# A change to a kernel

A Trainium2 kernel in raw Bass. Each change is traced through the code before it is run; then its result is given, and at the end why.

## The inputs

From the reference program:

~~~python
D_MODEL = 2048
BATCH = 1
SEQ = 256
DEPTH = 1
N_MIXERS = 4
Q_BLOCK = 128
EPS = 1e-6
FOX_HEADS = 16
FOX_HEAD_DIM = D_MODEL // FOX_HEADS
LRU_WIDTH = 2688
LRU_BLOCKS = 16
LRU_BLOCK_DIM = LRU_WIDTH // LRU_BLOCKS
CONV_WIDTH = 4
LRU_C = 8.0
SB_HEADS = 16
SB_HEAD_DIM = D_MODEL // SB_HEADS
MLSTM_HEADS = 4
MLSTM_QK_DIM = D_MODEL // 2 // MLSTM_HEADS
MLSTM_V_DIM = D_MODEL // MLSTM_HEADS
MLSTM_CHUNK = 64
MLSTM_M_INIT = -1e30
D_FF = 4 * D_MODEL
N_ATT_HEADS = 8
HEAD_DIM = 128
ATT_WIDTH = N_ATT_HEADS * HEAD_DIM
MOBA_BLOCK = 256
MOBA_TOPK = 3
Q_CHUNK = 128
N_SGU_GROUPS = 8
SGU_GROUP_DIM = 128
SGU_WIDTH = N_SGU_GROUPS * SGU_GROUP_DIM
SGU_CHUNK = 128
IN_SPLITS = (ATT_WIDTH, ATT_WIDTH, ATT_WIDTH, ATT_WIDTH,
             SGU_WIDTH, SGU_WIDTH, SGU_WIDTH,
             D_MODEL, D_MODEL)
IN_WIDTH = 4 * ATT_WIDTH + 3 * SGU_WIDTH + 2 * D_MODEL
NEG_INF = -1e30
_drawn_inputs = setup_inputs
def setup_inputs(seed=0):
    out = dict(first_inputs(seed))
    for name, value in second_inputs(seed + 1).items():
        if name != "x":
            out[name + "_2"] = value
    return out
def setup_inputs(seed=0):
    import zlib
    import numpy as np
    out = dict(_drawn_inputs(seed))
    spreads = {}
    factors = {'norm_g_2': 8.0,
     'q_norm_g_2': 25.024,
     'k_norm_g_2': 26.042,
     'sgu_norm_g_2': 27.012,
     'b_spatial_2': 4.703}
    for name, (base, spread) in spreads.items():
        noise = np.random.default_rng([zlib.crc32(name.encode()), seed]).standard_normal(out[name].shape)
        drawn = base * np.exp(spread * noise) if base else spread * noise
        out[name] = __import__('jax').numpy.asarray(drawn.astype(out[name].dtype))
    for name, factor in factors.items():
        out[name] = (out[name] * factor).astype(out[name].dtype)
    return out
~~~

## The kernel

This version passes the check below. Parts that the changes do not touch are left out, as marked.

~~~python
import collections
from contextlib import ExitStack
import concourse.bass as bass
from concourse import mybir
ALU = mybir.AluOpType
ACT = mybir.ActivationFunctionType
AX = mybir.AxisListType
F32 = mybir.dt.float32
F32R = mybir.dt.float32r
P = 128
TOK = 256
NT = TOK // P
D = 2048
KT = D // P
# ... lines 15 to 18 left out
RING = 4
TILE_CHUNKS = 2
GROUP_CHUNKS = 8
GROUP_COLS = 512
WIDE_CHUNKS = 16
# ... lines 24 to 32 left out
OUT_WIDE = 2
# ... lines 34 to 51 left out
GROUPS_BEFORE = {"fox_v": 0, "fox_out": 4, "mlp_head": 8, "mlp": 10, "qkv": 19, "gates": 24, "proj_b": 32,
                 "proj_a": 36, "out": 40}
RES_ADDS = [(0, 0, 256), (0, 256, 512), (0, 512, 1024), (1, 0, 512), (1, 512, 1024), (0, 1024, 1536),
# ... lines 55 to 65 left out
def build(nc, stream, x, x_turned, fox_w_f, fox_b_f, norm_rows, norm_cols, w_spatial, b_spatial, head_cols, out):
    fox_scratch = nc.dram_tensor("cum_rows", (FOX_HEADS, TOK), F32, kind="Internal").ap()
    with ExitStack() as ctx:
        def sb(name, shape, dt=F32):
            return ctx.enter_context(nc.sbuf_tensor(name, shape, dt))
        def sem(name):
            return ctx.enter_context(nc.semaphore(name))
# ... lines 73 to 101 left out
        cols = sb("cols", [P, 3, KT])
# ... lines 103 to 119 left out
        group_sum = wide[:, 0:NT * D].rearrange("p (t n) -> p t n", t=NT)
# ... lines 121 to 153 left out
        h_part = [gate_flat[:, 2048 + n * 512:2560 + n * 512] for n in range(4)]
# ... lines 155 to 175 left out
        bank = [ctx.enter_context(nc.psum_tensor(f"bank{n}", [P, 512], F32)) for n in range(8)]
# ... lines 177 to 182 left out
        out_bank = [bank[2:6], [bank[0], bank[6], bank[7], bank[1]]]
# ... lines 184 to 203 left out
        chunk_done = sem("chunk_done")
        half_group_done = sem("half_group_done")
# ... lines 206 to 284 left out
        join_step = sem("join_step")
# ... lines 286 to 301 left out
        vb_sums = sem("vb_sums")
# ... lines 303 to 331 left out
        out_ready = sem("out_ready")
        stored = sem("stored")
        block = ctx.enter_context(nc.Block())
        @block.sync
        def _(sp):
            def load(c, slot):
                sp.dma_start(raw[:, slot, :],
# ... lines 339 to 341 left out
            def load_res(n):
                block_cols = slice(n * GROUP_COLS, (n + 1) * GROUP_COLS)
                sp.dma_start(res[:, :, block_cols], x_rows[:, :, block_cols]).then_inc(res_in[n], 16)
            def load_turned(n):
                k0, k1 = TURNED_BLOCKS[n]
                here = slice(4096 + k0 * TOK if n else 4080, 4096 + k1 * TOK)
                there = slice(16 + k0 * TOK if n else 0, 16 + k1 * TOK)
                sp.dma_start(gate_flat[:, here], x_turned[:, there]).then_inc(x_feat_in[n], 16)
            def load_half(c, half):
                half_cols = slice(half * GROUP_COLS, (half + 1) * GROUP_COLS)
                sp.dma_start(raw[:, c, half_cols], stream[c, :, half_cols]).then_inc(first_landed[2 * c + half], 16)
# ... lines 353 to 361 left out
            load(3, 3)
            load_turned(5)
            for j in range(1, 4):
                for slot in range(RING):
                    sp.wait_ge(lo_ready, j * RING + (slot + 1 - RING))
                    load(j * RING + slot, slot)
                    if (j, slot) in ((1, 0), (1, 1)):
                        load_turned(6 + slot)
                    if (j * RING + slot) in (6, 8, 10, 12):
                        load_res((j * RING + slot - 6) // 2)
            with sp.Fori(4, N_CHUNKS // RING) as j:
                for slot in range(RING):
                    sp.wait_ge(lo_ready, j * RING + (slot + 1 - RING))
                    load(j * RING + slot, slot)
# ... lines 376 to 386 stand in the diff
                pe.wait_ge(tile_taken[b], taken + 1)
                for half in range(TILE_CHUNKS):
                    pe.wait_ge(hi_ready, c + (half + 1))
                    for k in range(8):
                        pe.matmul(tile_sum[b][:, :], w_hi[:, slot + half, k * P:(k + 1) * P],
                                  h_both[:, 8 * half + k, :], start=half == 0 and k == 0, stop=False)
                for half in range(TILE_CHUNKS):
                    pe.wait_ge(lo_ready, c + (half + 1))
                    for k in range(8):
                        mm = pe.matmul(tile_sum[b][:, 0:TOK], w_lo[:, slot + half, k * P:(k + 1) * P],
                                       h_both[:, 8 * half + k, 0:TOK], start=False, stop=half == 1 and k == 7)
                    mm.then_inc(chunk_done, 1)
            def group_chunk(c, slot, j, dst, x_hi, x_lo, chunks=GROUP_CHUNKS, k0=0):
                pe.wait_ge(lo_ready, c + 1)
                last = j == chunks - 1
                steps = [(k, t) for k in range(2) for t in range(NT)]
                if last:
                    steps = [(k, t) for t in range(NT) for k in range(2)]
                for k, t in steps:
                    w = slice(k * GROUP_COLS, (k + 1) * GROUP_COLS)
                    tt = slice(t * P, (t + 1) * P)
                    parts = ((x_hi, w_hi), (x_lo, w_hi), (x_hi, w_lo))
                    for n, (xt, wt) in enumerate(parts):
                        mm = pe.matmul(dst[t][:, :], xt[:, k0 + 2 * j + k, tt], wt[:, slot, w],
                                       start=j == 0 and k == 0 and n == 0, stop=last and k == 1 and n == 2)
                    if last and k == 1 and t == 0:
                        mm.then_inc(half_group_done, 1)
                mm.then_inc(chunk_done, 1)
            def half_chunk(c, slot, j, dst, x_hi, x_lo, t, between={}):
                pe.wait_ge(lo_ready, c + 1)
                tt = slice(t * P, (t + 1) * P)
                for k in range(2):
                    if k in between:
                        between[k]()
                    w = slice(k * GROUP_COLS, (k + 1) * GROUP_COLS)
                    parts = ((x_hi, w_hi), (x_lo, w_hi), (x_hi, w_lo))
                    for n, (xt, wt) in enumerate(parts):
                        mm = pe.matmul(dst[t][:, :], xt[:, 2 * j + k, tt], wt[:, slot, w],
                                       start=j == 0 and k == 0 and n == 0,
                                       stop=j == GROUP_CHUNKS - 1 and k == 1 and n == 2)
                if t == 1:
                    mm.then_inc(chunk_done, 1)
                elif j == GROUP_CHUNKS - 1:
                    mm.then_inc(half_group_done, 1)
# ... lines 431 to 444 left out
            def opening_chunk(j):
                def products(k, xt, wt, first=False):
                    w = slice(k * GROUP_COLS, (k + 1) * GROUP_COLS)
                    for t in range(NT):
                        mm = pe.matmul(group_bank[0][t][:, :], xt[:, 2 * j + k, t * P:(t + 1) * P], wt[:, j % RING, w],
                                       start=first, stop=False)
                    return mm
                if j < HALVED_CHUNKS:
                    for k in range(2):
# ... lines 454 to 465 left out
                        mm = products(k, h_hi, w_lo)
                else:
# ... lines 468 to 473 left out
                    for k in range(2):
                        mm = products(k, h_hi, w_lo)
                mm.then_inc(chunk_done, 1)
# ... lines 477 to 484 left out
            def turn_step(norm, s):
# ... lines 486 to 489 left out
                for k in range(2):
                    for n, t in enumerate(tokens):
                        f0 = j * 256 + k * P
                        mm = pe.transpose(turn_cols(norm, s, k)[:, n * P:(n + 1) * P], res[:, t, f0:f0 + P],
                                          ident[:, :])
                mm.then_inc(xt_done, 1)
# ... lines 496 to 509 left out
            def first_groups(c, taken, norm, before={}):
                def h_in(s):
                    pe.wait_ge(h_ready, step_count(norm, s) + 1)
                def half_by_parts(j, t):
                    def products(xt, wt, first=False):
                        for k in range(2):
                            mm = pe.matmul(group_bank[0][t][:, :], xt[:, 2 * j + k, t * P:(t + 1) * P],
                                           wt[:, j, k * GROUP_COLS:(k + 1) * GROUP_COLS],
                                           start=first and k == 0, stop=False)
                        return mm
# ... lines 520 to 522 left out
                    if t == 0 and j == 3:
# ... lines 524 to 526 left out
                        mm = products(h_hi, w_lo)
                    else:
# ... lines 529 to 531 left out
                        mm = products(h_lo, w_hi)
                    if t == 1:
                        mm.then_inc(chunk_done, 1)
# ... lines 535 to 551 left out
            def scores(n):
# ... lines 553 to 555 left out
                pe.matmul(score[:, P:384], q_head[:, P:TOK], k_head[:, :], start=True,
                          stop=True).then_inc(s_done, 1)
            def turn_probs(n):
                pe.wait_ge(prob_ready, 2 * n + 2)
                for b in range(3):
                    mm = pe.transpose(turned[:, b * P:(b + 1) * P], prob[:, b * P:(b + 1) * P], ident[:, :])
                mm.then_inc(t_done, 1)
            def weigh_values(n):
# ... lines 564 to 567 left out
                pe.matmul(pv_sum[:, 0:TOK], v_head[:, 0, :], probT[:, 0:TOK], start=True, stop=False)
                pe.matmul(pv_sum[:, P:TOK], v_head[:, 1, :], probT[:, TOK:384], start=False,
# ... lines 570 to 573 left out
            for k in range(KT):
                mm = pe.matmul(turned[:, :], f_cols[:, k, :], h_both[:, k, :], start=k == 0, stop=k == KT - 1)
            mm.then_inc(f_done, 1)
            def rows_of_rstd(norm):
                pe.wait_ge(diag_ready, norm)
                for t in range(NT):
                    mm = pe.matmul(score[:, t * P:(t + 1) * P], ones[:, :], rstd_diag[:, t, :],
                                   start=True, stop=True)
                mm.then_inc(rows_done, 1)
            def turn_gates():
                pe.wait_ge(f_rows_ready, 2)
                for t in range(NT):
                    mm = pe.matmul(turned[:, 256 + 16 * t:272 + 16 * t], f_rows[:, t * P:(t + 1) * P], f_fold,
                                   start=True, stop=True)
                mm.then_inc(f_turned, 1)
# ... lines 589 to 592 left out
            for b in range(NT):
                pe.matmul(turned[0:FOX_HEADS, 0:TOK], f_log[:, b, :], tri[:, b, :], start=b == 0, stop=b == 1)
            pe.matmul(turned[:, 256:272], tri[:, 0, 0:P], f_log[:, 0, :], start=True, stop=True)
            pe.matmul(turned[:, 272:288], tri[:, 0, P:TOK], f_log[:, 0, :], start=True, stop=False)
            pe.matmul(turned[:, 272:288], tri[:, 1, P:TOK], f_log[:, 1, :], start=False,
# ... lines 598 to 624 left out
            def turn_head(g):
# ... lines 626 to 628 left out
                for b in range(2):
                    for q in range(2):
                        for t in range(NT):
                            f0 = g * GROUP_COLS + (2 * b + q) * P
                            mm = pe.transpose(bank[6 + b][:, q * TOK + t * P:q * TOK + (t + 1) * P],
                                              head_h[:, t, f0:f0 + P], ident[:, :])
                    mm.then_inc(head_turned, 1)
# ... lines 636 to 644 left out
                else:
                    pe.wait_ge(ff_ready, g * 16 + kt - 7)
            def cols_of(n):
                return slice(n * GROUP_COLS, (n + 1) * GROUP_COLS)
            def product(dst, x_parts, w_parts, start=False, stop=False):
                pe.matmul(dst[:, :], x_parts[0], w_parts[0], start=start, stop=False)
                pe.matmul(dst[:, :], x_parts[1], w_parts[0], start=False, stop=False)
                return pe.matmul(dst[:, :], x_parts[0], w_parts[1], start=False, stop=stop)
            def w_block(slot, n):
                return [part[:, slot, cols_of(n)] for part in (w_hi, w_lo)]
            def wide_chunk(c, j, kt, plain, x, bank_free={}, final=False):
                first, last = j == 0, j == WIDE_CHUNKS - 1
                pe.wait_ge(lo_ready, c + j + 1)
                for t in range(NT):
                    for n in range(2):
# ... lines 660 to 666 stand in the diff
                        mm.then_inc(half_group_done, 1)
                mm.then_inc(chunk_done, 1)
            def seven_products(c, j, q, w, plain, seven, x, forms, x_formed, pairs=SEVEN_PAIRS):
                kt = 2 * pairs[q]
                slot = j % RING
                first, last = q == 0, q == len(pairs) - 1
                def x_block(k, t):
                    return [part[:, kt + k, t * P:(t + 1) * P] for part in x]
                def x_form(f):
                    return [part[:, q, f, :] for part in (forms.x_hi, forms.x_lo)]
                def w_form(f):
                    return [part[:, f, :] for part in (forms.w_hi, forms.w_lo)]
                pe.wait_ge(lo_ready, c + j + 1)
                product(seven[0], x_block(0, 0), w_block(slot, 0), first, last)
                pe.wait_ge(x_form_ready, x_formed + q + 1)
                product(seven[1], x_form(0), w_block(slot, 1), first, last).then_inc(chunk_done, 1)
                pe.wait_ge(lo_ready, c + j + 2)
                product(plain[0], x_block(1, 0), w_block(slot + 1, 0))
                product(plain[1], x_form(3), w_block(slot + 1, 1)).then_inc(chunk_done, 1)
                pe.wait_ge(form_lo_ready, steps_before(w) + q + 1)
                product(seven[3], x_form(2), w_form(1), first, last)
                product(seven[2], x_form(1), w_form(0), first, last)
                product(plain[2], x_block(1, 1), w_form(2)).then_inc(forms_done, 1)
            def joined(w):
                pe.wait_ge(join_step, 8 * w + 2)
            def fifth_read(w):
                return lambda: pe.wait_ge(join_step, 8 * w + 4)
            def wide_group(g, n):
                c = FIRST["mlp"] + g * 64 + 32 + 16 * n
                w = 2 * g + n
                plain, seven = plain_bank[n], seven_bank[n]
# ... lines 698 to 701 left out
                for j in range(0, WIDE_CHUNKS, 2):
# ... lines 703 to 705 left out
                    if j in SEVEN_AT:
                        if w:
                            pe.wait_ge(join_step, 8 * w)
# ... lines 709 to 711 left out
                        seven_products(c, j, SEVEN_AT.index(j), w, plain, seven, (a_hi, a_lo), mlp_forms, STEPS * g)
                        continue
                    tiles_read = {2 + b: lambda b=b: pe.wait_ge(tile_taken[b], g * 8 + 21) for b in range(2)}
                    for k in range(2):
                        wide_chunk(c, j + k, 2 * pair + k, plain, (a_hi, a_lo),
                                   tiles_read if n == 0 else {3: fifth_read(w - 1)})
            def qkv_group(i):
                c = FIRST["qkv"] + 16 + 16 * i
                w = WIDE_GROUPS + i
                plain, seven = h_bank[i % 2], h_seven[i % 2]
# ... lines 722 to 725 left out
                for j in range(0, WIDE_CHUNKS, 2):
                    pair = PAIR_ORDER[j // 2]
                    if j in SEVEN_AT:
                        if i:
                            pe.wait_ge(join_step, 8 * w)
                        else:
                            pe.wait_ge(group_taken[1], 8)
                        seven_products(c, j, SEVEN_AT.index(j), w, plain, seven, (h_hi, h_lo), qkv_forms,
                                       STEPS * FF_GROUPS)
                        continue
                    for k in range(2):
                        wide_chunk(c, j + k, 2 * pair + k, plain, (h_hi, h_lo),
# ... lines 738 to 752 left out
            pe.wait_ge(join_step, 8 * WIDE_GROUPS)
# ... lines 754 to 762 left out
            with pe.Fori(0, 4) as i:
                for b in range(2):
                    pe.wait_ge(w_s_ready, 1)
                    pe.wait_ge(vb_head_ready, i * 2 + (b + 1))
                    for t in range(NT):
                        mm = pe.matmul(mix_bank[b][:, t * P:(t + 1) * P], vb_head[b][:, t, :], one(w_s, i * 2 + b),
                                       start=True, stop=True)
                    mm.then_inc(mix_done, 1)
# ... lines 771 to 776 left out
            def gate_head(h, b, taken, first):
# ... lines 778 to 780 left out
                for j in range(GROUP_CHUNKS):
                    group_chunk(c + j, j % RING, j, gate_bank[b], h_hi, h_lo)
                    if j == 1:
                        if not first:
                            weigh_values(n - 1)
                        pe.wait_ge(qk_norm_ready, h * 2 + 2)
                        for q in range(4):
                            mm = pe.transpose(turned[:, q * P:(q + 1) * P], qk_norm[:, q, :], ident[:, :])
                        mm.then_inc(qk_turned, 1)
# ... lines 790 to 792 left out
            pe.wait_ge(join_step, 8 * (WIDE_GROUPS + QKV_WIDE))
# ... lines 794 to 800 left out
            def turn_merged(n):
# ... lines 802 to 804 left out
                for b in range(2):
                    for q in range(2):
                        for t in range(NT):
                            f0 = (2 * b + q) * P
                            mm = pe.transpose(bank[6 + b][:, q * TOK + t * P:q * TOK + (t + 1) * P],
                                              merged[n % 2][:, t, f0:f0 + P], ident[:, :])
                    mm.then_inc(merged_turned, 1)
# ... lines 812 to 824 left out
            def out_group(i):
# ... lines 826 to 831 left out
                for j in range(0, WIDE_CHUNKS, 2):
# ... lines 833 to 835 left out
                    if j in OUT_AT[i]:
                        if i:
                            pe.wait_ge(out_ready, 4)
# ... lines 839 to 852 left out
        def _(act):
            def split(c, slot, lap):
                act.wait_ge(chunk_done, c + 1)
# ... lines 856 to 880 left out
            def fox_att_hi(n):
                act.wait_ge(pv_done, n + 1)
                nc.scalar.activation(one(a_hi, n), pv_sum[:, 0:TOK], ACT.Copy).then_inc(att_hi, 1)
# ... lines 884 to 886 left out
            act.dma_start(cols[:, :, :], norm_cols).then_inc(cols_in, 16)
# ... lines 888 to 901 left out
            def first_half(c, half):
                half_cols = slice(half * GROUP_COLS, (half + 1) * GROUP_COLS)
                act.wait_ge(first_landed[2 * c + half], 16)
# ... lines 905 to 966 left out
            def group_squares(c, g, n, sums, done):
                act.wait_ge(half_group_done, GROUPS_BEFORE["fox_out"] + n + 1)
                for t in range(NT):
                    if t == 1:
                        act.wait_ge(chunk_done, c + GROUP_CHUNKS)
# ... lines 972 to 1009 left out
            def fox_square(t):
                if t == 0:
                    act.wait_ge(half_group_done, GROUPS_BEFORE["fox_out"] + 4)
                else:
                    act.wait_ge(chunk_done, FIRST["fox_out"] + 32)
# ... lines 1015 to 1023 left out
            def keep_head(g):
# ... lines 1025 to 1029 left out
                for t in range(NT):
                    half = head_h[:, t, g * GROUP_COLS:(g + 1) * GROUP_COLS]
                    nc.scalar.activation(half, half, ACT.Square).then_inc(head_squared, 1)
# ... lines 1033 to 1079 left out
            def first_part(w, forms, seven):
# ... lines 1081 to 1083 left out
                if w == WIDE_GROUPS + QKV_WIDE + 1:
                    act.wait_ge(out_ready, 4)
                nc.scalar.activation(forms.part[0], seven[0][:, :], ACT.Copy).then_inc(form_hi_ready, 1)
            def wide_splits(g, n):
                c = FIRST["mlp"] + g * 64 + 32 + 16 * n
                w = 2 * g + n
                for j in range(WIDE_CHUNKS):
# ... lines 1091 to 1093 left out
            def scale_addends(w, t):
                for n in range(2):
                    block = 2 * t + n
                    act.wait_ge(join_step, 8 * w + block + 5)
                    nc.scalar.activation(addend[block], addend[block], ACT.Copy,
# ... lines 1099 to 1101 left out
            def ff_square(n, t):
# ... lines 1103 to 1109 left out
                nc.scalar.activation(junk, group_sum[:, t, n * GROUP_COLS:(n + 1) * GROUP_COLS],
# ... lines 1111 to 1157 left out
            def vb_in(n):
                act.wait_ge(rstd_ready, 3)
                for t in range(NT):
# ... lines 1161 to 1163 left out
                    if m >= 2:
                        act.wait_ge(vb_sums, m - 1)
# ... lines 1166 to 1192 left out
            def qkv_squares(i, block, half):
                t, n = divmod(block, 2)
                if half == 0:
                    act.wait_ge(join_step, 8 * (WIDE_GROUPS + i) + block + 5)
                    if 4 * i + block >= 2:
                        act.wait_ge(qkv_sq, 4 * i + block - 1)
                for head in range(2 * half, 2 * half + 2):
                    at = i * 8 + 4 * n + head
                    ins = nc.scalar.activation(gelu_a[:, n, head * P:(head + 1) * P],
                                               h_part[block][:, head * P:(head + 1) * P], ACT.Square,
                                               scale=rstd[:, t:t + 1], accum_out=head_sq[:, t, at:at + 1])
                if half == 1:
                    ins.then_inc(qkv_sq, 1)
            def qkv_scale(i, block):
                t, n = divmod(block, 2)
                act.wait_ge(join_step, 8 * (WIDE_GROUPS + i) + block + 5)
                start = i * 1024 + n * GROUP_COLS
                nc.scalar.activation(qkv[:, t, start:start + GROUP_COLS], h_part[block], ACT.Copy,
                                     scale=rstd[:, t:t + 1]).then_inc(qkv_in, 1)
            def qkv_part(i, at):
                block, piece = divmod(at, 3)
                if piece < 2:
                    qkv_squares(i, block, piece)
# ... lines 1216 to 1223 stand in the diff
                        for at in parts_after.get(j, ()):
                            qkv_part(i - 1, at)
            for block in range(4):
                qkv_scale(QKV_WIDE - 1, block)
            def uz_chunks(base, i, b):
                return (FIRST["sgu_uz"] + base * 16 + (i * 4 + 2 * b),
                        i + (FIRST["sgu_uz"] // RING + base * 4 + 1))
            act.wait_ge(forms_done, STEPS * (WIDE_GROUPS + QKV_WIDE))
            with act.Fori(0, 4) as i:
                for b in range(2):
                    g = i * 2 + b
                    c, lap = uz_chunks(0, i, b)
                    split(c, 2 * b, lap)
                    act.wait_ge(uz_scaled, g + 1)
# ... lines 1238 to 1262 left out
            def gate_head(h, b, first):
# ... lines 1264 to 1268 left out
                nc.scalar.activation(q_head[:, :], turned[:, 0:TOK], ACT.Copy,
                                     scale=hscale[:, 0:1]).then_inc(q_ready, 1)
                if not first:
# ... lines 1272 to 1290 left out
            def merged_to_hi(n):
                for b in range(2):
                    act.wait_ge(merged_turned, 2 * n + b + 1)
                    for q in range(2):
                        nc.scalar.activation(h_hi[:, 4 * n + 2 * b + q, :], bank[6 + b][:, q * TOK:(q + 1) * TOK],
# ... lines 1296 to 1315 left out
            for j in range(4, WIDE_CHUNKS):
                wide_split(c, w, j, out_forms, out_seven[0], OUT_AT[0])
            for j in range(WIDE_CHUNKS - RING):
                wide_split(c + 16, w + 1, j, out_forms, out_seven[1], OUT_AT[1])
        @block.vector
        def _(dve):
# ... lines 1322 to 1339 left out
            def soften(n, add):
                dve.wait_ge(s_done, n + 1)
                nc.vector.tensor_tensor(logit[:, :], score[:, 0:384], add[:, :], ALU.add).then_inc(logit_ready, 1)
# ... lines 1343 to 1355 left out
            def fox_att_lo(n):
                dve.wait_ge(att_hi, n + 1)
                nc.vector.tensor_tensor(one(a_lo, n), pv_sum[:, 0:TOK], one(a_hi, n).bitcast(F32),
                                        ALU.subtract).then_inc(att_ready, 1)
            def add_halves(dst, bank_rows):
                return nc.vector.tensor_reduce(dst, bank_rows[:, :].rearrange("p (s t) -> p t s", s=2), AX.X,
                                               ALU.add)
# ... lines 1363 to 1368 left out
            def scale_of_rows(norm):
                dve.wait_ge(sumsq_ready, 8 * norm + 8)
                nc.vector.tensor_reduce(sq_all[:, :], sq_sum[:, :, :], AX.X, ALU.add).then_inc(mean_ready, 1)
# ... lines 1372 to 1376 left out
            def keep_rows(n):
                dve.wait_ge(rows_done, n)
                nc.vector.tensor_copy(rstd_rows[:, :], score[:, 0:TOK]).then_inc(rows_ready, 1)
            def keep_v(n):
                g = n % 2
                dve.wait_ge(chunk_done, FIRST["fox_v"] + 8 * (n + 1))
                cols_n = slice(n * GROUP_COLS, (n + 1) * GROUP_COLS)
                for t in range(NT):
                    nc.vector.tensor_scalar(fox_v[:, t, cols_n], group_bank[g][t][:, :], rstd[:, t:t + 1], None,
# ... lines 1386 to 1388 left out
            def first_half(c, half):
                half_cols = slice(half * GROUP_COLS, (half + 1) * GROUP_COLS)
                if c == 0 and half == 0:
                    dve.wait_ge(opening_step, 1)
                else:
                    dve.wait_ge(first_hi, 2 * c + half)
# ... lines 1395 to 1433 left out
            nc.vector.tensor_tensor(f_fold, ident[0:3 * FOX_HEADS, 0:FOX_HEADS],
                                    ident[0:3 * FOX_HEADS, 2 * FOX_HEADS:3 * FOX_HEADS], ALU.add).then_inc(f_rows_ready, 1)
# ... lines 1436 to 1439 left out
            for t in range(NT):
                nc.vector.scalar_tensor_tensor(out=f_z[:, t, :], in0=turned[:, 256 + 16 * t:272 + 16 * t],
                                               scalar=rstd[:, t:t + 1], in1=b_f[:, t, :], op0=ALU.mult,
                                               op1=ALU.add).then_inc(f_z_ready, 1)
# ... lines 1444 to 1457 left out
            nc.vector.tensor_scalar(cum_neg, turned[0:FOX_HEADS, 0:TOK], -1.0, None, ALU.mult).then_inc(cum_ready, 1)
            nc.vector.tensor_copy(cum_cols[:, :, :],
                                  turned[:, 256:288].rearrange("p (t h) -> p t h", t=NT)).then_inc(cum_ready, 1)
            def fox_head(h, heads_before):
                c = FIRST["fox_qk"] + h * 4
                rest(c, 0)
                dve.wait_ge(chunk_done, c + 2)
# ... lines 1465 to 1476 left out
                dve.wait_ge(chunk_done, c + 4)
# ... lines 1478 to 1491 left out
            def total_squares(t):
                nc.vector.tensor_reduce(sq_all[:, t:t + 1], sq_sum[:, t, :], AX.X, ALU.add).then_inc(post_mean, 1)
            def next_rest(k):
                rest(k, k % RING)
            def add_res(norm, n):
                t, start, end = RES_ADDS[n]
                cols_n = slice(start, end)
# ... lines 1499 to 1502 left out
                nc.vector.scalar_tensor_tensor(out=res[:, t, cols_n], in0=group_sum[:, t, cols_n],
                                               scalar=post_rstd[:, t:t + 1], in1=res[:, t, cols_n],
                                               op0=ALU.mult, op1=ALU.add).then_inc(res_added, 1)
# ... lines 1506 to 1535 left out
            def fox_gain(n, t):
                cols_n = slice(n * GROUP_COLS, (n + 1) * GROUP_COLS)
                dve.wait_ge(group_sq, 2 * n + t + 1)
                nc.vector.tensor_tensor(group_sum[:, t, cols_n], group_bank[n % 2][t][:, :],
                                        rowg[:, cols_n], ALU.mult).then_inc(group_gained, 1)
# ... lines 1541 to 1567 left out
            def mlp_tiles(g, i):
                c = FIRST["mlp"] + g * 64
                for b in range(2):
# ... lines 1571 to 1576 left out
                    dve.wait_ge(chunk_done, c_b + 2)
# ... lines 1578 to 1597 left out
            def x_forms(g, q):
# ... lines 1599 to 1602 left out
                nc.vector.tensor_tensor(s1, a21, a22, ALU.add).then_inc(x_form_step, 1)
# ... lines 1604 to 1615 left out
            def w_blocks(slot):
# ... lines 1617 to 1638 left out
            def plain_drain(w, c, t, n, plain, half_groups, part):
                block = 2 * t + n
                if t == 0:
                    dve.wait_ge(half_group_done, half_groups)
                else:
                    dve.wait_ge(chunk_done, c + WIDE_CHUNKS)
                dve.wait_ge(join_step, 8 * w + 4)
                nc.vector.tensor_tensor(part[block], part[block], plain[block][:, :], ALU.add).then_inc(join_step, 1)
# ... lines 1647 to 1652 left out
            def join_seven(w, seven, part):
# ... lines 1654 to 1658 left out
                nc.vector.tensor_tensor(part[1], part[0], p6, ALU.add).then_inc(join_step, 1)
                if mlp_again:
                    dve.wait_ge(added[1][0], 16 * w)
                dve.wait_ge(join_step, 8 * w + 1)
                nc.vector.tensor_tensor(part[2], part[1], p7, ALU.add).then_inc(join_step, 1)
                dve.wait_ge(join_step, 8 * w + 2)
                nc.vector.tensor_tensor(part[1], part[1], p5, ALU.add).then_inc(join_step, 1)
                if mlp_again:
                    dve.wait_ge(added[1][1], 16 * w)
                nc.vector.tensor_tensor(part[3], part[2], p5, ALU.add).then_inc(join_step, 1)
# ... lines 1669 to 1686 left out
            def wide_join(c, w, seven, part):
                rests(c + 12, range(2))
                join_seven(w, seven, part)
# ... lines 1690 to 1697 left out
            def add_half(g, n, b, t):
                c = FIRST["mlp"] + g * 64
                if t == 0:
                    dve.wait_ge(half_group_done, GROUPS_BEFORE["mlp"] + WIDE_GROUPS + n - 1)
                else:
                    dve.wait_ge(chunk_done, c + (n * 8 + 40))
                dve.wait_ge(added[t][n - 2], 16 * (WIDE_GROUPS - 1))
                dst = group_sum[:, t, bass.ds(n * GROUP_COLS, GROUP_COLS)]
                nc.vector.scalar_tensor_tensor(out=dst, in0=group_bank[b][t][:, :],
                                               scalar=rstd_sq[:, t:t + 1], in1=dst, op0=ALU.mult,
                                               op1=ALU.add).then_inc(ff_sum_ready, 1)
# ... lines 1709 to 1713 left out
            def ff_gain(n, t):
                cols_n = slice(n * GROUP_COLS, (n + 1) * GROUP_COLS)
                dve.wait_ge(ff_sq, (2 * t + n if n < 2 else 2 * n + t) + 1)
                nc.vector.tensor_tensor(group_sum[:, t, cols_n], group_sum[:, t, cols_n],
                                        rowg[:, cols_n], ALU.mult).then_inc(group_gained, 1)
# ... lines 1719 to 1766 left out
            def h_forms(q, lap=0):
# ... lines 1768 to 1773 left out
                for b in range(2):
                    kt = 2 * pair + b
                    nc.vector.tensor_tensor(h_sum[b], h_hi[:, kt, :].bitcast(F32), h_lo[:, kt, :].bitcast(F32),
                                            ALU.add).then_inc(x_form_step, 1)
# ... lines 1778 to 1781 left out
                nc.vector.tensor_tensor(s1, a21, a22, ALU.add).then_inc(x_form_step, 1)
# ... lines 1783 to 1792 left out
            dve.wait_ge(chunk_done, c)
# ... lines 1794 to 1805 left out
            def vb_cubes(n, t):
                m = 2 * n + t
                dve.wait_ge(vb_sq1, m + 1)
                nc.vector.tensor_scalar(gelu_b[:, t, :], gelu_a[:, t, :], GELU_CUBE, 1.0, ALU.mult,
                                        ALU.add).then_inc(vb_step, 1)
# ... lines 1811 to 1813 left out
            def vb_gelus(n):
                cols_n = slice(n * GROUP_COLS, (n + 1) * GROUP_COLS)
                for t in range(NT):
                    dve.wait_ge(vb_tanh, 2 * n + t + 1)
                    nc.vector.scalar_tensor_tensor(out=vb[:, t, cols_n], in0=gelu_a[:, t, :], scalar=1.0,
                                                   in1=vb[:, t, cols_n], op0=ALU.add,
                                                   op1=ALU.mult).then_inc(vb_gelu, 1)
            def vb_totals(n):
                for t in range(NT):
                    dve.wait_ge(vb_sq2, 2 * n + t + 1)
                    nc.vector.tensor_reduce(vb_sq[:, t, 4 * n:4 * n + 4],
                                            gelu_a[:, t, :].rearrange("p (h d) -> p h d", h=4), AX.X,
                                            ALU.add).then_inc(vb_sums, 1)
            for t in range(NT):
                vb_cubes(0, t)
            next_rest(c + 12)
            vb_gelus(0)
            next_rest(c + 13)
            keep_rows(2)
            vb_totals(0)
            next_rest(c + 14)
            next_rest(c + 15)
            outer_sums(STEPS * WIDE_GROUPS, c + 20, 0, qkv_forms)
            inner_sum(STEPS * WIDE_GROUPS, 0, qkv_forms)
            last_sum(STEPS * WIDE_GROUPS, 0, qkv_forms)
            next_rest(c + 16)
            vb_cubes(1, 0)
            next_rest(c + 17)
            form_rest(STEPS * WIDE_GROUPS, qkv_forms, WIDE_GROUPS)
            vb_cubes(1, 1)
# ... lines 1844 to 1854 stand in the diff
                    qkv_drain(QKV_WIDE - 1, t, n)
            dve.wait_ge(qkv_in, 4 * QKV_WIDE)
            dve.wait_ge(rows_ready, 2)
            def scale_tile(b, c, g):
                dve.wait_ge(chunk_done, c + 2)
                add_halves(uz_x[b], tile_sum[b]).then_inc(uz_summed, 1)
                dve.wait_ge(uz_summed, g + 1)
                dve.sem_inc(tile_taken[b], 1)
                nc.vector.tensor_tensor(uz_x[b], uz_x[b], rstd_rows[:, :], ALU.mult).then_inc(uz_scaled, 1)
                dve.wait_ge(uz_scaled, g + 1)
            with dve.Fori(0, 4) as i:
                for b in range(2):
                    g = i * 2 + b
                    c = FIRST["sgu_uz"] + (i * 4 + 2 * b)
# ... lines 1869 to 1871 left out
                    nc.vector.tensor_scalar(uz_b[b], uz_a[b], GELU_CUBE, 1.0, ALU.mult, ALU.add).then_inc(uz_step, 1)
# ... lines 1873 to 1876 left out
                    nc.vector.scalar_tensor_tensor(out=one(u_gelu, g), in0=uz_b[b], scalar=1.0,
                                                   in1=uz_x[b], op0=ALU.add, op1=ALU.mult).then_inc(u_ready, 1)
            dve.wait_ge(scale_made, 2)
            dve.wait_ge(sgu_in, 32)
            with dve.Fori(0, 4) as i:
                for b in range(2):
# ... lines 1883 to 1885 left out
                    for t in range(NT):
                        nc.vector.scalar_tensor_tensor(out=mixed[:, t * P:(t + 1) * P],
                                                       in0=mix_bank[b][:, t * P:(t + 1) * P], scalar=hscale[:, 2:3],
                                                       in1=one(b_s, g), op0=ALU.mult,
                                                       op1=ALU.add).then_inc(mixed_ready, 1)
# ... lines 1891 to 1896 left out
                    nc.vector.scalar_tensor_tensor(out=uz_b[b], in0=uz_a[b], scalar=1.0, in1=uz_x[b],
                                                   op0=ALU.add, op1=ALU.mult).then_inc(zb_silu, 1)
# ... lines 1899 to 1905 left out
            with dve.Fori(0, 4) as i:
                for b in range(2):
# ... lines 1908 to 1912 left out
                    nc.vector.scalar_tensor_tensor(out=one(za_silu, g), in0=uz_a[b], scalar=1.0,
                                                   in1=uz_x[b], op0=ALU.add, op1=ALU.mult).then_inc(za_ready, 1)
                    rest(c + 1, 2 * b + 1)
            def moba_gated(n):
                dve.wait_ge(pv_done, n + 1)
                nc.vector.scalar_tensor_tensor(out=att_f[:, :], in0=pv_sum[:, 0:TOK], scalar=0.5,
# ... lines 1919 to 1926 left out
            def gate_head(h, first):
# ... lines 1928 to 1931 left out
                nc.vector.tensor_scalar(k_head[:, :], turned[:, TOK:2 * TOK], hcols[:, 1:2], None,
                                        ALU.mult).then_inc(k_ready, 1)
                if not first:
# ... lines 1935 to 1937 left out
                if not first:
# ... lines 1939 to 1949 left out
            for n in range(4):
# ... lines 1951 to 1956 left out
                cols_n = slice(n * GROUP_COLS, (n + 1) * GROUP_COLS)
                cols_b = slice(D + n * GROUP_COLS, D + (n + 1) * GROUP_COLS)
                dve.wait_ge(gate_ready, 2 * (4 + n) + 2)
                for t in range(NT):
                    nc.vector.scalar_tensor_tensor(out=merge_b[:, t, cols_n], in0=gate[:, t, cols_b], scalar=1.0,
                                                   in1=gate_bank[n % 2][t][:, :], op0=ALU.add,
# ... lines 1963 to 1965 left out
            def merged_to_lo(n):
                for b in range(2):
                    dve.wait_ge(merged_hi, 4 * n + 2 * b + 2)
                    for q in range(2):
                        kt = 4 * n + 2 * b + q
                        nc.vector.scalar_tensor_tensor(out=h_lo[:, kt, :], in0=bank[6 + b][:, q * TOK:(q + 1) * TOK],
# ... lines 1972 to 1974 left out
            for n in range(4):
# ... lines 1976 to 1979 left out
                cols_n = slice(n * GROUP_COLS, (n + 1) * GROUP_COLS)
                if n >= 2:
                    dve.wait_ge(merged_turned, 2 * n - 2)
                for t in range(NT):
                    nc.vector.scalar_tensor_tensor(out=merged[n % 2][:, t, :], in0=gate[:, t, cols_n], scalar=1.0,
                                                   in1=gate_bank[n % 2][t][:, :], op0=ALU.add,
# ... lines 1986 to 1988 left out
                for t in range(NT):
                    nc.vector.tensor_tensor(merged[n % 2][:, t, :], merged[n % 2][:, t, :], merge_b[:, t, cols_n],
                                            ALU.add).then_inc(merged_f, 1)
            c = FIRST["out"]
            w = WIDE_GROUPS + QKV_WIDE
            def out_block(i, t, n):
                start = i * 1024 + n * GROUP_COLS
                return slice(start, start + GROUP_COLS)
            def add_rows(i):
                dve.wait_ge(join_step, 8 * (w + i) + 4)
                for block in range(4):
                    t, n = divmod(block, 2)
                    nc.vector.tensor_tensor(h_part[block], h_part[block], res[:, t, out_block(i, t, n)],
                                            ALU.add).then_inc(join_step, 1)
            def out_drain(i, t, n):
                block = 2 * t + n
                if t == 0:
                    dve.wait_ge(half_group_done, GROUPS_BEFORE["out"] + i + 1)
                elif i == 1 and n == 0:
                    dve.wait_ge(half_group_done, GROUPS_BEFORE["out"] + 3)
                else:
                    dve.wait_ge(chunk_done, c + 16 * i + WIDE_CHUNKS)
                dve.wait_ge(join_step, 8 * (w + i) + block + 5)
                nc.vector.tensor_tensor(group_sum[:, t, out_block(i, t, n)], h_part[block], out_bank[i][block][:, :],
                                        ALU.add).then_inc(out_ready, 1)
# ... lines 2014 to 2017 left out
            for j in range(2, RING):
                rest(c + j, j)
            h_forms_lo(0, 1)
            h_forms(1, 1)
            h_forms_lo(1, 1)
            wide_step(c, w, 0, out_forms, None, OUT_AT[0])
            wide_step(c, w, 1, out_forms, None, OUT_AT[0])
            rests(c + 12, range(2))
            join_seven(w, out_seven[0], h_part)
            rests(c + 12, range(2, RING))
            add_rows(0)
            wide_step(c + 16, w + 1, 0, out_forms, lambda t, n: out_drain(0, t, n), OUT_AT[1])
            wide_step(c + 16, w + 1, 1, out_forms, None, OUT_AT[1])
            rests(c + 24, range(2))
# ... lines 2032 to 2040 stand in the diff
            nc.gpsimd.memset(ident[:, :], 0.0).then_inc(consts_made, 1)
            pool.wait_ge(consts_made, 2)
            nc.gpsimd.affine_select(out=ident[:, :], in_=ident[:, :], compare_op=ALU.not_equal, fill=1.0, base=0,
                                    pattern=[[-1, P]], channel_multiplier=1).then_inc(consts_made, 1)
            nc.gpsimd.memset(ones[:, :], 1.0).then_inc(consts_made, 1)
            nc.gpsimd.memset(f_zero.bitcast(F32), 0.0).then_inc(f_zeroed, 1)
            def pow_norm(dst, n, var, ready):
                nc.gpsimd.tensor_scalar(mean_sq[:, :], sq_all[:, :], 1.0 / D, EPS, ALU.mult,
                                        ALU.add).then_inc(var, 1)
                pool.wait_ge(var, n)
                nc.gpsimd.tensor_tensor(dst[:, :], mean_sq[:, :], half_neg[:, 0:2], ALU.pow).then_inc(ready, 1)
            pool.wait_ge(consts_made, 4)
            nc.gpsimd.memset(mask[:, :], 0.0).then_inc(consts_made, 1)
            pool.wait_ge(consts_made, 5)
            for b in (0, 2):
# ... lines 2056 to 2060 left out
            nc.gpsimd.affine_select(out=tri, in_=tri, compare_op=ALU.is_ge, fill=0.0, base=0,
                                    pattern=[[-P, NT], [1, TOK]], channel_multiplier=-1).then_inc(consts_made, 1)
# ... lines 2063 to 2069 left out
            pool.dma_start(rowg[:, :], norm_rows[0:1, :].broadcast_to([P, D])).then_inc(rowg_in, 16)
# ... lines 2071 to 2073 left out
            pool.dma_start(cum_rows.rearrange("p h t -> p (h t)"),
                           fox_scratch.rearrange("(o h) t -> o (h t)", o=1).broadcast_to([P, FOX_HEADS * TOK])
# ... lines 2076 to 2078 left out
            def stage_fox(h, first):
                if not first:
                    pool.wait_ge(logit_ready, h)
                c0, c1 = [one(cum_cols[:, t:t + 1, :].rearrange("p a h -> p h a"), h) for t in range(NT)]
                rows = one(cum_rows, h)
                nc.gpsimd.tensor_tensor(bias[:, 0:P], rows[:, 0:P], c0.broadcast_to([P, P]),
                                        ALU.add).then_inc(bias_step, 1)
                nc.gpsimd.tensor_tensor(bias[:, P:384], rows, c1.broadcast_to([P, TOK]),
                                        ALU.add).then_inc(bias_step, 1)
                pool.wait_ge(bias_step, h * 2 + 2)
                nc.gpsimd.tensor_tensor(bias[:, :], bias[:, :], mask[:, :], ALU.add).then_inc(bias_ready, 1)
                if not first:
# ... lines 2091 to 2095 left out
            def pow_post(n):
                t = n % 2
                pool.wait_ge(post_mean, n + 1)
                nc.gpsimd.tensor_scalar(mean_sq[:, t:t + 1], sq_all[:, t:t + 1], 1.0 / D, EPS, ALU.mult,
                                        ALU.add).then_inc(post_var, 1)
# ... lines 2101 to 2106 left out
            nc.gpsimd.memset(wide[:, 0:NT * D], 0.0).then_inc(zeroed, 1)
            pool.wait_ge(mean_ready, 2)
            pow_norm(rstd, 2, var_ready, rstd_ready)
            def add_up(w, t, n, src):
                start = 1024 * (w % 2) + GROUP_COLS * n
                pool.dma_start(group_sum[:, t, start:start + GROUP_COLS], src,
                               accum_op=ALU.add).then_inc(added[t][n], 16)
# ... lines 2114 to 2120 left out
            pool.dma_start(rowg[:, :], norm_rows[1:2, :].broadcast_to([P, D])).then_inc(rowg_in, 16)
# ... lines 2122 to 2130 left out
            pool.wait_ge(vb_sums, 4)
            nc.gpsimd.tensor_scalar(vb_sq[:, :, :], vb_sq[:, :, :], 0.25 / P, EPS, ALU.mult,
                                    ALU.add).then_inc(head_step, 1)
# ... lines 2134 to 2138 left out
            def rows_by_head(dst, src, r, h):
                for t in range(NT):
                    s = src[:, t, bass.ds(h * P, P)]
                    c = r[:, t, bass.ds(h, 1)].broadcast_to([P, P])
                    ins = nc.gpsimd.tensor_tensor(dst[:, t, :], s, c, ALU.mult)
# ... lines 2144 to 2153 left out
            nc.gpsimd.tensor_scalar(head_sq[:, :, :], head_sq[:, :, :], 1.0 / P, EPS, ALU.mult,
                                    ALU.add).then_inc(head_step, 1)
# ... lines 2156 to 2160 left out
            def stage_moba(h, first):
                if not first:
# ... lines 2163 to 2165 left out
                if first:
# ... lines 2167 to 2188 left out
def kernel(**inputs):
# ... lines 2190 to 2196 left out
    fox_q = feature_tiles(fox[:, 0:D]).reshape(FOX_HEADS, TILE_CHUNKS, P, CHUNK)
    fox_k = feature_tiles(fox[:, D:2 * D]).reshape(FOX_HEADS, TILE_CHUNKS, P, CHUNK)
    parts = [
        token_groups(fox[:, 2 * D:3 * D]),
# ... lines 2201 to 2203 left out
    for g in range(FF_GROUPS):
# ... lines 2205 to 2207 left out
        parts += [feature_tiles(w1[:, g * D + head:(g + 1) * D])]
# ... lines 2209 to 2240 left out
~~~

## The check

Each version is built for the chip and then run in the instruction-level simulator with its race detector on. The run must end, and the outputs must be finite and agree with the reference within bounds. A version can fail by a data race, a semaphore race, a deadlock, NaN or inf, wrong values, a read of memory that it has not written, or a refusal by the build. The simulator fills memory that was never written with NaN and refuses most reads of bytes that still belong to an earlier tile.

## Change 1, to the kernel above

~~~diff
--- before.py
+++ after.py
@@ -376,11 +376,13 @@
             for i in range(OUT_WIDE):
                 for t in range(NT):
                     for k in range(2):
-                        n = 2 * i + k
+                        rows, start = slice(t * P, (t + 1) * P), (2 * i + k) * GROUP_COLS
                         sp.wait_ge(out_ready, 4 * i + 2 * t + k + 1)
-                        cols_n = slice(n * GROUP_COLS, (n + 1) * GROUP_COLS)
-                        sp.dma_start(out[0, t * P:(t + 1) * P, cols_n], group_sum[:, t, cols_n]).then_inc(stored, 16)
-            sp.wait_ge(stored, 16 * 4 * NT)
+                        end = start + (TOK if (i, t, k) == (1, 1, 1) else GROUP_COLS)
+                        sp.dma_start(out[0, rows, start:end], group_sum[:, t, start:end]).then_inc(stored, 16)
+            sp.wait_ge(out_ready, 4 * OUT_WIDE + 1)
+            sp.dma_start(out[0, P:, D - TOK:], group_sum[:, 1, D - TOK:]).then_inc(stored, 16)
+            sp.wait_ge(stored, 16 * (4 * NT + 1))
         @block.tensor
         def _(pe):
             def feature_tile(c, slot, taken, b):
@@ -660,7 +662,13 @@
                         if first and 2 * t + n in bank_free:
                             bank_free[2 * t + n]()
                         x_block = [part[:, kt, t * P:(t + 1) * P] for part in x]
-                        mm = product(plain[2 * t + n], x_block, w_block(j % RING, n), first, last)
+                        dst, w_blocks = plain[2 * t + n], w_block(j % RING, n)
+                        if last and final and (t, n) == (1, 1):
+                            product(dst[:, 0:TOK], x_block, [part[:, 0:TOK] for part in w_blocks]).then_inc(half_group_done, 1)
+                            mm = product(dst[:, TOK:GROUP_COLS], x_block,
+                                         [part[:, TOK:GROUP_COLS] for part in w_blocks], False, True)
+                        else:
+                            mm = product(dst, x_block, w_blocks, first, last)
                         if last and final and (t, n) == (1, 0):
                             mm.then_inc(half_group_done, 1)
                     if last and t == 0:
@@ -1216,8 +1224,9 @@
                 else:
                     qkv_scale(i, block)
             parts_after = {0: (0, 1), 2: (2, 3), 3: (4, 5), 6: (6, 7), 7: (8, 9), 10: (10, 11)}
-            act.wait_ge(vb_sums, 4)
             for i in range(QKV_WIDE):
+                if i == 1:
+                    act.wait_ge(vb_sums, 4)
                 for j in range(0 if i else RING, WIDE_CHUNKS):
                     wide_split(c + 16 + 16 * i, WIDE_GROUPS + i, j, qkv_forms, h_seven[i % 2])
                     if i:
@@ -1844,11 +1853,12 @@
             next_rest(c + 18)
             vb_gelus(1)
             next_rest(c + 19)
-            vb_totals(1)
             for i in range(QKV_WIDE):
                 for q in range(0 if i else 1, STEPS):
                     wide_step(c + 16 + 16 * i, WIDE_GROUPS + i, q, qkv_forms,
                               (lambda t, n: qkv_drain(i - 1, t, n)) if i and q == 0 else None)
+                    if i == 0 and q == 1:
+                        vb_totals(1)
                 wide_join(c + 16 + 16 * i, WIDE_GROUPS + i, h_seven[i % 2], h_part)
             for t in range(NT):
                 for n in range(2):
@@ -2032,9 +2042,18 @@
             join_seven(w + 1, out_seven[1], h_part)
             rests(c + 24, range(2, RING))
             add_rows(1)
-            for t in range(NT):
-                for n in range(2):
-                    out_drain(1, t, n)
+            for block in range(3):
+                t, n = divmod(block, 2)
+                out_drain(1, t, n)
+            for half in range(2):
+                if half == 0:
+                    dve.wait_ge(half_group_done, GROUPS_BEFORE["out"] + 4)
+                else:
+                    dve.wait_ge(chunk_done, c + 2 * WIDE_CHUNKS)
+                dve.wait_ge(join_step, 8 * (w + 1) + 8)
+                cols = slice(half * TOK, (half + 1) * TOK)
+                nc.vector.tensor_tensor(group_sum[:, 1, D - GROUP_COLS:][:, cols], h_part[3][:, cols],
+                                        out_bank[1][3][:, cols], ALU.add).then_inc(out_ready, 1)
         @block.gpsimd
         def _(pool):
             nc.gpsimd.memset(half_neg[:, :], -0.5).then_inc(consts_made, 1)
~~~

### Trace

1. The hunks, in diff order.
 - SP: stores of `group_sum` to `out`. The eighth store narrows to 256 columns, a ninth store is added at `out_ready` 9, and the final `stored` wait becomes 144.
 - PE `wide_chunk`: in the last chunk of a `final` group, block (1,1) is split into column halves of one bank. An extra `half_group_done` increment sits between them.
 - ACT: the wait on `vb_sums` 4 moves from before the QKV loop to the start of its trip i=1.
 - DVE: `vb_totals(1)` moves after `wide_step` q=1 of i=0. It reads `gelu_a` and writes `vb_sq`.
 - DVE tail: blocks 0 to 2 drain as before. Block 3 drains as two 256-column adds with separate waits and two `out_ready` increments. A Python name `cols` is assigned there.

2. Stores. For i=1, t=1, k=1, `start` is 3*512=1536 and `end` is 1792, at `out_ready` 4+2+1+1=8. The added store covers `D - TOK:` = 1792 to 2048, rows 128 to 255, at 4*2+1=9. DVE increments once for each of seven blocks, then twice for the halves of block 3, making nine. All increments come from DVE adds in order. Half 0 writes 1536:1792 and half 1 writes 1792:2048, matching waits 8 and 9. There are nine DMAs of 16, and 16*(4*2+1)=144. The columns and counts agree.

3. Other readers of `out_ready`. PE and ACT have printed waits at 4, which concern the first group's four drains. Group 0 still gives exactly four, so those thresholds keep their meaning.

4. Matmul halves. In the last chunk j=15, so `first` is false, and the default `start=False` matches it. `dst[:, 0:TOK]` with weight columns 0:256 of the block, then 256:512 with the same columns, reproduces the old 512-column product. The three products per half keep the hi/lo combinations. Nothing restarts accumulation and the has-written bits remain set, so the arithmetic is unchanged.

5. Does the missing `stop` on columns 0:256 matter? The Trainium skill's PSUM page says the last-matmul flag has no observable effect on hardware, and that a synchronised read of a partial sum is allowed. The values in the left half are complete after its third product. On hardware the flag alone is no fault.

6. `half_group_done` counts. Group 0 leaves base+1. In group 1, the t=0 increment gives base+2, block (1,0) gives base+3, and the new left half gives base+4. The base is 40. DVE waits for 42 on blocks 0 and 1, 43 on block 2, and 44 on half 0. PE is the only incrementer and the order fits. The call that passes `final=True` is in lines left out; the pre-existing base+3 wait implies it is made for group 1 only. No count is short in the printed lines.

7. What does each half of block 3 touch in PSUM? `out_bank[1]` is `[bank[0], bank[6], bank[7], bank[1]]`, so block 3 is `bank[1]`, one [128, 512] fp32 bank of 2 KiB. PE runs:
 - three matmuls into `bank[1]` columns 0:256, the third incrementing `half_group_done` to 44;
 - three matmuls into `bank[1]` columns 256:512, the third carrying `chunk_done`.
 DVE, once at 44 and after its own `join_step` condition, reads `out_bank[1][3][:, 0:256]` on all 128 partitions.

8. Is anything holding the second three matmuls back until that DVE read has finished, or holding the read until they have finished? Between the two `product` calls there is no `pe.wait_ge`. The half-0 DVE wait is 44, met before the second half's matmuls. The `join_step` threshold 8*(w+1)+8 is reached by `add_rows(1)`, which is DVE work issued before the drains, so it says nothing about PE. Only half 1 waits on `chunk_done` c+32. The DVE read of `bank[1]` is therefore unordered with PE writes into the same bank and all four quadrants.

9. Do the disjoint columns save it? Byte ranges 0:1024 and 1024:2048 do not overlap, so this is no byte-level race. The Trainium skill's PSUM page states that TensorE writing and VectorE reading one bank × quadrant at once is a collision even at disjoint columns of the bank, with an error notification and mostly wrong read data. Its rule is to guard by bank and quadrant. The older split at (1,0) was safe in this respect, since block 2 is `bank[7]` and the next products went to `bank[1]`.

10. Could timing keep them apart? DVE may still be busy with block 2 from `bank[7]` when 44 arrives, as that add covers 512 PSUM columns. PE issues three 256-column products in the meantime. Overlap depends on durations, but no semaphore excludes it, and a check based on ordering does not need the overlap.

11. Moved `vb_totals(1)`. It reads `gelu_a` for t=0,1 after `vb_sq2` 3 and 4. The printed later writer of `gelu_a` is `qkv_squares`, reached only from `qkv_part` under `if i:`. The moved ACT wait at i=1 precedes every such call, so the read closes before the overwrite. `vb_sums` still reaches 4 by the same four reductions.

12. Does the move make a cycle? DVE step q=1 needs ACT work of group i=0. Keeping ACT's old wait would have made ACT await a reduction behind that step; the new position removes that dependence. Pool waits on `vb_sums` 4 before scaling `vb_sq` and simply starts later. Any alias of the form buffers with `gelu_a` is in lines left out. `STEPS` is also left out, so the firing of `q == 1` rests on an unseen constant.

13. The name `cols`. The assignment in the DVE function makes it local there, hiding the SBUF tensor `cols`. An earlier DVE line or nested helper reading that tensor would fail while the program is built. No printed DVE line reads `cols`, and many are left out, so this stays open without being a finding. The slices themselves are legal: `group_sum[:, 1, 1536:]` is [128, 512] and both halves fit; the output is SBUF, with only one input from PSUM.

14. Weighing. Stores, counts and the GELU reordering close on printed lines. The remaining fault is the unordered PE write and DVE read within `bank[1]` of step 8, which the hardware forbids though the columns differ. It arises at the last chunk of the last group. The forecast is a data race in the form of a PSUM bank conflict. The remaining doubt is whether the detector flags disjoint columns of one bank.

Verdict before the run: it fails with a data race (chance of passing: 27 in 100).

### Result

The version failed with a data race.

~~~text
PsumBankConflict: PSUM bank conflict (core 0): DVE READ(bank1) and the earlier PE WRITE(bank1) both use PSUM bank 1, partitions 0-31, and nothing orders them: the earlier instruction is PE instruction #8659 and engine DVE is only synchronized with PE instructions through #8656.
Prior Instruction I-7682 :  PE Matmult out=[dt.float32@bank1_set+256:[[512, 128], [1, 256]]] in=[dt.float32r@w_lo_set+3840:[[4096, 128], [1, 256]], dt.float32r@h_both_set+7808:[[8192, 128], [1, 128]]] start_tensor_calc=False stop_tensor_calc=True tile_size=(128, 128) tile_position=(0, 0)  update:S[chunk_done]++1
Current Instruction I-13323 : DVE TensorTensor wait:S[join_step]>=96 out=[dt.float32@wide_set+3584:[[6144, 128], [1, 256]]] in=[dt.float32@gate_set+3584:[[8192, 128], [1, 256]], dt.float32@bank1_set:[[512, 128], [1, 256]]] op=AluOpType.add  update:S[out_ready]++1
~~~

## Trying a fix

Steps 8 and 9 found it. DVE reads `bank1` columns 0:256; PE #8659 writes columns 256:512 of it, while DVE has synchronized only through #8656, the left half's last product. Half 0 must wait for `chunk_done` at `c + 2 * WIDE_CHUNKS`, with both adds and stores kept.

~~~diff
--- before.py
+++ after.py
@@ -2047,8 +2047,5 @@
                 out_drain(1, t, n)
             for half in range(2):
-                if half == 0:
-                    dve.wait_ge(half_group_done, GROUPS_BEFORE["out"] + 4)
-                else:
-                    dve.wait_ge(chunk_done, c + 2 * WIDE_CHUNKS)
+                dve.wait_ge(chunk_done, c + 2 * WIDE_CHUNKS)
                 dve.wait_ge(join_step, 8 * (w + 1) + 8)
                 cols = slice(half * TOK, (half + 1) * TOK)
~~~

The last `chunk_done` increment sits on the final product into `bank[1]`, so both reads now follow every PE write there. The fourth `half_group_done` increment remains, unwaited for and ordered behind the three counted ones. The `out_ready` thresholds 8 and 9 and the `stored` total 144 are untouched, and no wait runs from PE back to these adds. The small remaining risk is a fault in the final stores that the conflict hid. Chance of passing: 93 in 100.

The patched version passed the check.

The run confirms that waiting for the last product into the bank closes the conflict; the patched version was not run on a chip. The patch cures the fault. It gives up draining the left half while PE forms the right one, and keeps the two adds and the ninth store. PE's column split stays, but no printed wait now needs its `half_group_done` increment, so both could be removed. The moved `vb_totals(1)` was not tested alone.

## Why change 1 failed

What decides is the rule of the Trainium skill's PSUM page: two engines may not use one bank × quadrant unordered, whatever the columns. Before the change, `out_drain(1, 1, 1)` read the block only after `chunk_done` had reached the group's end, behind PE's last write to the bank.

On a chip the overlap is harmful: the page measured TensorE-write with VectorE-read at disjoint columns of a bank as an error with status 1004, and says colliding readers mostly get wrong data. Whether this kernel's timing overlaps there is not run.

The trace in hindsight. Steps 8 and 9 decided it, and they hold. The message settles step 14's doubt: the checker does flag disjoint columns of one bank. It also shows that the split of step 6, whose `final=True` call is left out, was made for the group that ends in `bank[1]`. The patched version keeps the ninth store, the moved `vb_totals(1)` and the local name `cols`, so the doubt of step 13 about a hidden SBUF tensor closes, and the left-out `STEPS` and aliases of step 12 caused no failure in that run.

To carry over. When a matmul's output is split by columns so that another engine can drain the first part early, check whether both parts share a PSUM bank and quadrant; if so, either the drain must wait for the last matmul into that bank and quadrant, or the later matmuls must wait until the drain has finished.
